# A change to a kernel

A Trainium2 kernel in raw Bass. Each change is traced through the code before it is run; then its result is given, and at the end why.

## The inputs

From the reference program:

~~~python
D_MODEL = 1024
BATCH = 1
SEQ = 256
DEPTH = 1
GDN_HEADS = 8
GDN_DK = 128
GDN_DV = 128
GDN_CONV = 4
GDN_CHUNK = 64
NSA_HEADS = 8
NSA_GROUPS = 2
NSA_DH = 128
CMP_BLOCK = 32
CMP_STRIDE = 16
CMP_HIDDEN = 256
SEL_BLOCK = 64
SEL_TOPN = 16
WINDOW = 512
NSA_Q_BLOCK = 32
FORCE_BONUS = 1000.0
REL_BUCKETS = 32
REL_MAX_DIST = 1024
FFN_HIDDEN = ((8 * D_MODEL + 3 * 256 - 1) // (3 * 256)) * 256
NORM_EPS = 1e-6
GDN_QK_W = GDN_HEADS * GDN_DK
GDN_V_W = GDN_HEADS * GDN_DV
NSA_W = NSA_HEADS * NSA_DH
NSA_KV_W = NSA_GROUPS * NSA_DH
IN_SPLITS = (GDN_QK_W, GDN_QK_W, GDN_V_W, GDN_V_W, GDN_HEADS, GDN_HEADS,
             NSA_W, 6 * NSA_KV_W, 3 * NSA_HEADS, 2 * D_MODEL)
IN_WIDTH = sum(IN_SPLITS)
kernel_name = "hybrid_gdn_nsa_gated_merge_swiglu"
_drawn_inputs = setup_inputs
def setup_inputs(seed: int = 0) -> dict:
    key = jax.random.key(seed)
    ks = jax.random.split(key, 21)
    L = DEPTH
    f32 = jnp.float32
    def nrm(k, shape, scale):
        return jax.random.normal(k, shape, f32) * scale
    dt = jnp.exp(jax.random.uniform(ks[5], (L, GDN_HEADS), f32, math.log(1e-3), math.log(1e-1)))
    return {
        "x": nrm(ks[0], (BATCH, SEQ, D_MODEL), 1.0),
        "norm1_w": 1.0 + nrm(ks[1], (L, D_MODEL), 0.02),
        "w_in": nrm(ks[2], (L, D_MODEL, IN_WIDTH), D_MODEL ** -0.5),
        "conv_w": nrm(ks[3], (L, GDN_CONV, 2 * GDN_QK_W + GDN_V_W), GDN_CONV ** -0.5),
        "a_log": jnp.log(jax.random.uniform(ks[4], (L, GDN_HEADS), f32, 1.0, 16.0)),
        "dt_bias": dt + jnp.log(-jnp.expm1(-dt)),
        "gdn_norm_w": 1.0 + nrm(ks[6], (L, GDN_DV), 0.02),
        "cmp_pe": nrm(ks[7], (L, 2, CMP_BLOCK, NSA_DH), 0.02),
        "cmp_w1": nrm(ks[8], (L, 2, CMP_BLOCK * NSA_DH, CMP_HIDDEN), (CMP_BLOCK * NSA_DH) ** -0.5),
        "cmp_w2": nrm(ks[9], (L, 2, CMP_HIDDEN, NSA_DH), CMP_HIDDEN ** -0.5),
        "q_norm_w": 1.0 + nrm(ks[10], (L, NSA_DH), 0.02),
        "k_norm_w": 1.0 + nrm(ks[11], (L, 3, NSA_DH), 0.02),
        "rel_bias": nrm(ks[12], (REL_BUCKETS, NSA_HEADS), 0.5),
        "w_proj_a": nrm(ks[13], (L, GDN_V_W, D_MODEL), GDN_V_W ** -0.5),
        "w_proj_b": nrm(ks[14], (L, NSA_W, D_MODEL), NSA_W ** -0.5),
        "w_out": nrm(ks[15], (L, D_MODEL, D_MODEL), D_MODEL ** -0.5),
        "norm2_w": 1.0 + nrm(ks[16], (L, D_MODEL), 0.02),
        "w_gate": nrm(ks[17], (L, D_MODEL, FFN_HIDDEN), D_MODEL ** -0.5),
        "w_up": nrm(ks[18], (L, D_MODEL, FFN_HIDDEN), D_MODEL ** -0.5),
        "w_down": nrm(ks[19], (L, FFN_HIDDEN, D_MODEL), FFN_HIDDEN ** -0.5),
    }
def setup_inputs(seed=0):
    import zlib
    import numpy as np
    out = dict(_drawn_inputs(seed))
    spreads = {}
    factors = {'norm1_w': 4.28,
     'gdn_norm_w': 8.0,
     'cmp_pe': 43.521,
     'q_norm_w': 8.0,
     'k_norm_w': 8.0,
     'norm2_w': 13.517,
     'rel_bias': 4.98}
    for name, (base, spread) in spreads.items():
        noise = np.random.default_rng([zlib.crc32(name.encode()), seed]).standard_normal(out[name].shape)
        drawn = base * np.exp(spread * noise) if base else spread * noise
        out[name] = jnp.asarray(drawn.astype(out[name].dtype))
    for name, factor in factors.items():
        out[name] = (out[name] * factor).astype(out[name].dtype)
    return out
~~~

## The kernel

This version passes the check below. Parts that the changes do not touch are left out, as marked.

~~~python
import math
from contextlib import ExitStack
import concourse.bass as bass
import numpy as np
from concourse import mybir
D_MODEL, SEQ = 1024, 256
HEADS, DH = 8, 128
GROUPS = 2
CMP_BLOCK, CMP_STRIDE, CMP_HIDDEN = 32, 16, 256
NCMP = SEQ // CMP_STRIDE - CMP_BLOCK // CMP_STRIDE + 1
CONV = 4
REL_BUCKETS, REL_MAX_DIST = 32, 1024
FFN = ((8 * D_MODEL + 3 * 256 - 1) // (3 * 256)) * 256
EPS = 1e-6
P = 128
TT = SEQ // P
KT = D_MODEL // P
CW = 256
LEVELS = int(math.log2(P))
NEG = -1e30
GQ, GK, GV, GZ = (i * D_MODEL for i in range(4))
GA = 4 * D_MODEL
NQ = GA + 2 * HEADS
NKV = NQ + D_MODEL
KV_W = GROUPS * DH
NGATE = NKV + 6 * KV_W
MGATE = NGATE + 3 * HEADS
NSMALL = 2 * HEADS + 3 * HEADS
ROW_N1, ROW_N2, ROW_GDN, ROW_QN, ROW_KN, ROW_PE = 0, KT, 2 * KT, 2 * KT + 1, 2 * KT + 2, 2 * KT + 5
NROWS = ROW_PE + 2 * CMP_BLOCK
# ... lines 31 to 46 left out
CHUNKS = weight_chunks()
AT = {k: n for n, k in enumerate(CHUNKS)}
TOKEN_MAJOR = ("ks", "vs", "kw", "vw", "wo")
NO_BANK = ("cmpk", "cmpv", "dn", "gu")
COPIED = ("gk", "gq", "gv", "nq", "ks", "vs", "kw", "vw", "kc", "vc")
UNSPLIT = ("cmpk", "cmpv")
BANK_USE, COPY_NO = {}, {}
# ... lines 54 to 58 left out
BANK_USER = {u: n for n, u in BANK_USE.items()}
SPLIT = [n for n, (k, _) in enumerate(CHUNKS) if k not in UNSPLIT]
SPLIT_NO = {n: s for s, n in enumerate(SPLIT)}
LAST_OF_KIND = (("pb", 3),)
SUB = 16
NSUB = P // SUB
FIRST_LEVEL = int(math.log2(SUB))
STAGES = ["row", "kt", "vt", "knT", "gram", "kq"]
# ... lines 67 to 69 left out
NB = 4
GRING = 3
RSQ_A, RSQ_B = 0.703952253, 2.38924456
RSQ_C = 1.0 / (RSQ_A * 3.0 / 8.0) ** 2
def stage_use(name, b):
    return NB * STAGES.index(name) + b
FIRST_STAGE_SLOT = AT["gv", 3] + 1
UNITS = [(h, t) for h in range(HEADS) for t in range(TT)]
FIRST_UNIT = 2 * AT["gz", 2] + 1
STAGE_AT = {("kc", 0, 1): "row", ("vc", 0, 0): "kt", ("vc", 0, 1): "vt", ("cmpk", 0, 0): "knT", ("cmpk", 0, 1): "gram", ("cmpk", 1, 0): "kq",
            ("cmpv", 0, 0): "X4", ("vs", 0, 0): "Y4", ("vs", 0, 1): "T4", ("cmpv", 1, 0): "X5", ("vw", 0, 0): "Y5", ("vw", 0, 1): "T5",
            ("cmpv", 2, 0): "X6", ("gz", 0, 0): "Z6", ("gz", 0, 1): "w0", ("cmpv", 3, 0): "s1", ("gz", 1, 0): "v1", ("gz", 1, 1): "o1"}
def slot_stages(n, half):
    where = CHUNKS[n] + (half,) if n < len(CHUNKS) else None
    return [STAGE_AT[where]] if where in STAGE_AT else []
EARLY_SPLIT = {AT["nq", 1]: AT["nq", 2], AT["nq", 3]: AT["ks", 0], AT["kw", 0]: AT["vs", 0],
               AT["vs", 0]: AT["vw", 0], AT["vw", 0]: AT["gz", 0], AT["gz", 0]: AT["gz", 1]}
LATE_IN_SLOT = (AT["vs", 0], AT["vw", 0], AT["gz", 0])
TAIL = range(AT["gz", 2], AT["pa", 3])
def slot_splits(n):
    if n - 1 in TAIL:
        return []
    if n in EARLY_SPLIT:
        return [EARLY_SPLIT[n]]
    return [] if n + 1 in EARLY_SPLIT.values() else [n + 1]
def slot_solves(n, half):
    return (n, half) == (AT["nq", 2], 0)
W2_K, TURN_KC, TURN_KS, LOGITS_C, TURN_KW, TURN_LC, TURN_PC, W2_V = range(8)
MISC_SLOTS = {W2_K: (AT["kw", 0], 0), TURN_KC: (AT["vs", 0], 0), TURN_KS: (AT["vs", 0], 1), LOGITS_C: (AT["cmpv", 1], 1),
              TURN_KW: (AT["vw", 0], 0), TURN_LC: (AT["vw", 0], 1), TURN_PC: (AT["gz", 0], 1), W2_V: (AT["gz", 3], 0)}
SOFTMAX_C = (AT["cmpv", 2], 0)
TURN_O = {(AT["mga", 0], 0): [0, 1], (AT["mga", 0], 1): [2], (AT["mga", 1], 0): [3]}
SPLIT_YA = {(AT["mga", 0], 1): [0, 1], (AT["mga", 1], 0): [2], (AT["mga", 1], 1): [3]}
def slot_misc(n, half):
    return [m for m, where in MISC_SLOTS.items() if where == (n, half)]
def slot_units(n, half):
    i = 2 * n + half - FIRST_UNIT
    return [i] if 0 <= i < len(UNITS) + 3 else []
def hybrid_block(nc, x, norm1_w, w_in, conv_w, a_log, dt_bias, gdn_norm_w, cmp_pe, cmp_w1, cmp_w2,
# ... lines 109 to 111 left out
    ALU, ACT, AX = mybir.AluOpType, mybir.ActivationFunctionType, mybir.AxisListType
    ctx = ExitStack()
    with ctx:
        KB = 1024
        base = 16512
        cursor = [base]
        def at(name, addr, shape, dt=f32):
            return nc.alloc_sbuf_tensor_at(name, shape, dt, offset=addr)
        def take(nbytes):
            a = cursor[0]
            cursor[0] += (nbytes + 31) // 32 * 32
            return a
        def own(name, shape, dt=f32):
            n = int(np.prod(shape[1:])) * (1 if dt == u8 else 4)
            return at(name, take(n), shape, dt)
        NRAW, NSPL = 3, 2
        raw = [own(f"raw{i}", [P, KT, CW]) for i in range(NRAW)]
        w_hi = [own(f"w_hi{i}", [P, KT, CW], f32r) for i in range(NSPL)]
# ... lines 130 to 143 left out
        def ar(i, name, shape=(P, 16, P), dt=f32, off=0):
            return at(name, arena + i * 8 * KB + off, list(shape), dt)
# ... lines 146 to 201 left out
        cols_a = ar(8, "cols_a", (P, CONV * 24), off=512)
        levels = own("levels", [P, 2 * LEVELS, P], u8)
        onehot = at("onehot", sc_at + 2560, [REL_BUCKETS + 1, 384])
        relb = own("relb", [REL_BUCKETS + 1, HEADS])
        bias_v = at("bias_v", pt_at + 2560, [HEADS, 384])
        cols_b = own("cols_b", [P, NROWS])
# ... lines 208 to 217 left out
        wk = own("wk", [P, 3])
        zw = own("zw", [P, 1])
# ... lines 220 to 223 left out
        ps = [ctx.enter_context(nc.psum_tensor(f"ps{i}", [P, 512], f32)) for i in range(8)]
        stream_ps = ps[0:2]
        gdn_ps = ps[2:5]
        log_ps, pt_ps, pv_ps = ps[5], ps[6], ps[7]
        def sem(name):
            return ctx.enter_context(nc.semaphore(name))
        raw_in = [sem(f"raw_in{i}") for i in range(NRAW)]
        hi_done, lo_done = sem("hi_done"), sem("lo_done")
        first_hi, first_lo = sem("first_hi"), sem("first_lo")
        rstd_ready = sem("rstd_ready")
        half_done = sem("half_done")
        copied = sem("copied")
        x_in, vec_in, ident_in, const_in, levels_in, small_in, misc_in = sem("x_in"), sem("vec_in"), sem("ident_in"), sem("const_in"), sem("levels_in"), sem("small_in"), sem("misc_in")
        bias_out, bias_in = sem("bias_out"), sem("bias_in")
        csum_mm, csum_out, csum_tr = sem("csum_mm"), sem("csum_out"), sem("csum_tr")
# ... lines 239 to 241 left out
        pre_pe, pre_dve, pre_act = sem("pre_pe"), sem("pre_dve"), sem("pre_act")
# ... lines 243 to 267 left out
        gside, uside = sem("gside"), sem("uside")
        x1_rstd, rows_mm, rows_out, dn_last = sem("x1_rstd"), sem("rows_mm"), sem("rows_out"), sem("dn_last")
        x1_done, gsum_done, usum_done, sg_done, gu_done, g_hi_done, g_lo_done, fin = (sem(n) for n in (
            "x1_done", "gsum_done", "usum_done", "sg_done", "gu_done", "g_hi_done", "g_lo_done", "fin"))
        def wait_lo(eng, s):
            if s == 0:
                eng.wait_ge(first_lo, 2)
            else:
                eng.wait_ge(lo_done, s)
        def wait_bank(eng, n):
            kind, i = CHUNKS[n]
            if kind == "gu":
                if i == 0:
                    eng.wait_ge(x1_done, 3)
                elif i >= 2:
                    eng.wait_ge(usum_done, i - 1)
            if n not in BANK_USE or BANK_USE[n] < 2:
                return
            m = BANK_USER[BANK_USE[n] - 2]
            kind, i = CHUNKS[m]
            if kind in COPIED:
                eng.wait_ge(copied, COPY_NO[m] + 1)
            elif kind in ("mga", "mgb"):
                eng.wait_ge(mg_done, i + 1 + (4 if kind == "mgb" else 0))
            else:
                eng.wait_ge({"gz": zs_done, "pa": pa_done, "pb": pb_read, "wo": x1_done}[kind], i + 1)
        def gu_banks(i):
            first = 2 * (i % 2)
            return (ps[first + 1], ps[first]) if BANK_USE[AT["wo", 3]] % 2 == 0 else (ps[first], ps[first + 1])
        def chunk_source(n):
            kind, i = CHUNKS[n]
            wide = lambda w, c: w.rearrange("(k p) n -> p k n", p=P)[:, :, c:c + CW]
            first = {"gk": GK, "gq": GQ, "gv": GV, "gz": GZ, "nq": NQ, "kc": NKV, "vc": NKV + KV_W, "ks": NKV + 2 * KV_W,
                     "vs": NKV + 3 * KV_W, "kw": NKV + 4 * KV_W, "vw": NKV + 5 * KV_W, "mga": MGATE, "mgb": MGATE + D_MODEL}
            if kind in first:
                return [(slice(0, CW), wide(w_in[0], first[kind] + i * CW))]
            if kind in ("pa", "pb", "wo"):
                return [(slice(0, CW), wide({"pa": w_proj_a, "pb": w_proj_b, "wo": w_out}[kind][0], i * CW))]
            if kind in ("cmpk", "cmpv"):
                w = cmp_w1[0, 0 if kind == "cmpk" else 1].rearrange("(j p) n -> p j n", p=P)
                return [(slice(0, CW), w[:, i * KT:(i + 1) * KT, :])]
            if kind == "gu":
                return [(slice(0, P), w_gate[0].rearrange("(k p) n -> p k n", p=P)[:, :, i * P:(i + 1) * P]),
                        (slice(P, CW), w_up[0].rearrange("(k p) n -> p k n", p=P)[:, :, i * P:(i + 1) * P])]
            return [(None, w_down[0].rearrange("(k p) n -> p k n", p=P)[:, 2 * i:2 * i + 2, :])]
        def tap(k, a, j):
            tile_no = {0: 8, 1: 0, 2: 16}[k // 4] + 2 * (k % 4) + a
            return cols_a[:, j * 24 + tile_no:j * 24 + tile_no + 1]
        def loads_before(n):
            return sum(len(chunk_source(m)) for m in range(n % NRAW, n + 1, NRAW))
        def wait_use(eng, name, b):
            u = stage_use(name, b)
            eng.wait_ge(g_out[u % GRING], u // GRING + 1)
        def level_columns(name):
            return {f"X{LEVELS - 1}": slice(0, P // 2), f"Z{LEVELS - 1}": slice(P // 2, P)}.get(name, slice(0, P))
        def level_tiles(l):
            s = 2 << l
            if l < LEVELS - 1:
                return [(slice(s * d, s * d + s),) * 2 for d in range(P // s)]
            return [(slice(0, P // 2), slice(P // 2, P))]
        def problems(t, b):
            return t[:, 4 * b:4 * b + 4, :]
        def window(c, r, g):
            dst = flat[:].rearrange("p j (g n) -> p j g n", g=GROUPS)[:, 16 * r:16 * r + 16, g, 0:NCMP]
            src = cmp_raw[:, c, g, :].rearrange("p (n j) -> p j n", j=CMP_STRIDE)[:, :, r:r + NCMP]
            e = cols_b[:, ROW_PE + c * CMP_BLOCK + r * 16:ROW_PE + c * CMP_BLOCK + (r + 1) * 16]
            return dst, src, e.unsqueeze(2).to_broadcast([P, 16, NCMP])
        def pcol(name, b):
            return col[name][:, 2 * b:2 * b + 2, :].rearrange("p h t -> p (h t)")
        def wide_col(name, b):
            return pcol(name, b).unsqueeze(2).to_broadcast([P, 4, P])
        block = ctx.enter_context(nc.Block())
        @block.sync
        def _(sp):
            sp.dma_start(x_sb[:], x[0].rearrange("(t p) d -> p t d", p=P)).then_inc(x_in, 16)
            sp.dma_start(ident[:], c_ident).then_inc(ident_in, 16)
            def load_chunk(n):
                if n >= NRAW:
                    m = n - NRAW
                    if m in SPLIT_NO:
                        sp.wait_ge(hi_done, SPLIT_NO[m] + 1)
                        wait_lo(sp, SPLIT_NO[m])
                    else:
                        sp.wait_ge(half_done, 2 * m + 2)
                for where, src in chunk_source(n):
                    r = raw[n % NRAW]
                    dst = r[:, :, where] if where is not None else r[:].rearrange("p k c -> p (k c)").rearrange("p (k c) -> p k c", k=2)
                    sp.dma_start(dst, src).then_inc(raw_in[n % NRAW], 16)
            load_chunk(0)
            sp.wait_ge(vec_in, 112)
            load_chunk(1)
            sp.dma_start(upper[:], c_upper).then_inc(const_in, 16)
            sp.dma_start(negmask[:], c_negmask).then_inc(const_in, 16)
            load_chunk(2)
            wi = w_in[0].rearrange("(k p) n -> p k n", p=P)
            sp.dma_start(wsm[:, :, 0:2 * HEADS], wi[:, :, GA:GA + 2 * HEADS]).then_inc(small_in, 16)
            sp.dma_start(wsm[:, :, 2 * HEADS:], wi[:, :, NGATE:NGATE + 3 * HEADS]).then_inc(small_in, 16)
            for n in range(3, len(CHUNKS)):
                load_chunk(n)
            for i in range(4):
                sp.wait_ge(fin, i + 1)
                t, c = i // 2, i % 2
                sp.dma_start(out[0].rearrange("(t p) d -> p t d", p=P)[:, t, c * 512:(c + 1) * 512],
                             out_sb[:, t, c * 512:(c + 1) * 512]).then_inc(out_done, 16)
            sp.wait_ge(out_done, 64)
        @block.gpsimd
        def _(pool):
# ... lines 375 to 377 left out
            nc.gpsimd.memset(ones_nq[:], 1.0).then_inc(ones_set, 1)
            nc.gpsimd.memset(relb[:], 1.0).then_inc(relb_set, 1)
            pool.wait_ge(relb_set, 1)
            pool.dma_start(relb[0:REL_BUCKETS, :], rel_bias).then_inc(misc_in, 16)
            pool.dma_start(onehot[:], c_onehot).then_inc(misc_in, 16)
            pool.dma_start(rowvalid[:], c_rowvalid).then_inc(misc_in, 16)
            pool.dma_start(par[:, 0, :], a_log[0:1, :].to_broadcast([P, HEADS])).then_inc(misc_in, 16)
            pool.dma_start(par[:, 1, :], dt_bias[0:1, :].to_broadcast([P, HEADS])).then_inc(misc_in, 16)
            nc.gpsimd.memset(flat[:], 0.0).then_inc(flat_zero, 1)
            pool.wait_ge(hi_done, 1)
            nc.gpsimd.tensor_tensor(w_lo[0][:, KT // 2:, :], raw[0][:, KT // 2:, :], w_hi[0][:, KT // 2:, :].bitcast(f32),
                                    ALU.subtract).then_inc(first_lo, 1)
            for k in range(8):
                pool.wait_ge(conv_done, k + 1)
                if k == 4:
                    pool.wait_ge(csum_mm, 1)
                src = (kT if k < 4 else qT)[:, 4 * (k % 4):4 * (k % 4) + 4, :]
                nc.gpsimd.tensor_tensor(csq[k % 4][:].rearrange("p a (t c) -> p (a t) c", t=TT), src, src, ALU.mult).then_inc(conv_sq, 1)
# ... lines 396 to 398 left out
            pool.wait_ge(ident_in, 16)
            pool.wait_ge(pre_dve, 3)
            pool.dma_start(bias_rows, bias_v[:].unsqueeze(1).to_broadcast([HEADS, 32, 384])).then_inc(bias_out, 16)
            for b in range(NB):
                pool.wait_ge(et_ready, b + 1)
# ... lines 404 to 411 left out
            for a in range(4):
                pool.dma_start(bias_g[32 * a:32 * a + 32, :, :],
                               bass.AP(bias_rows.tensor, P - 1 - 32 * a, [[383, 32], [384 * 32, HEADS], [1, SEQ]])).then_inc(bias_in, 16)
            pool.dma_start(cmp2[:], cmp_w2[0].rearrange("c (k p) d -> p c k d", p=P)).then_inc(cmp2_in, 16)
            nc.gpsimd.memset(Db[:], 0.0).then_inc(d_init, 1)
# ... lines 417 to 440 left out
            def scale_o(b):
                pool.wait_ge(of_ready, 1)
                nc.gpsimd.tensor_tensor(problems(kT, b), problems(kT, b), wide_col("of", b), ALU.mult).then_inc(on_ready, 1)
            def scale_probs(j):
                w = P * (UNITS[j][1] + 1)
                c2 = slice(2 * (j % 3), 2 * (j % 3) + 2)
                pool.wait_ge(fac_ready, j + 1)
                nc.gpsimd.tensor_tensor(sc[j % 3][:, :, 0:w], sc[j % 3][:, :, 0:w], scol["fac"][:, c2].unsqueeze(2).to_broadcast([P, 2, w]),
                                        ALU.mult).then_inc(p_done, 1)
# ... lines 450 to 458 left out
        def _(act):
            count = [0]
            def link(ins):
                count[0] += 1
                ins.then_inc(act_step, 1)
                act.wait_ge(act_step, count[0])
            act.dma_start(rows_a[:], conv_w[0].rearrange("j (c p) -> (j c) p", p=P)).then_inc(vec_in, 16)
            act.dma_start(rows_b[ROW_N1:ROW_N1 + KT, :], norm1_w[0].rearrange("(k p) -> k p", p=P)).then_inc(vec_in, 16)
            act.dma_start(rows_b[ROW_N2:ROW_N2 + KT, :], norm2_w[0].rearrange("(k p) -> k p", p=P)).then_inc(vec_in, 16)
            act.dma_start(rows_b[ROW_GDN:ROW_GDN + 1, :], gdn_norm_w).then_inc(vec_in, 16)
            act.dma_start(rows_b[ROW_QN:ROW_QN + 1, :], q_norm_w).then_inc(vec_in, 16)
            act.dma_start(rows_b[ROW_KN:ROW_KN + 3, :], k_norm_w[0]).then_inc(vec_in, 16)
            act.dma_start(rows_b[ROW_PE:NROWS, :], cmp_pe[0].rearrange("c j d -> (c j) d")).then_inc(vec_in, 16)
            def split_hi(n):
                if n not in SPLIT_NO:
                    return
                s = SPLIT_NO[n]
                act.wait_ge(raw_in[n % NRAW], 16 * loads_before(n))
                if s >= NSPL:
                    act.wait_ge(half_done, 2 * SPLIT[s - NSPL] + 2)
                nc.scalar.activation(w_hi[s % NSPL][:], raw[n % NRAW][:], ACT.Copy).then_inc(hi_done, 1)
            act.wait_ge(ones_set, 1)
            nc.scalar.activation(warm[:], ones[:, 0:1], ACT.Exp)
            act.wait_ge(x_in, 16)
            nc.scalar.activation(xn_sb[:, 0, :], x_sb[:, 0, :], ACT.Square, accum_out=scol["x"][:, 0:1]).then_inc(xss, 1)
            act.wait_ge(rstd_ready, 1)
            nc.scalar.activation(xn_sb[:, 1, :], x_sb[:, 1, :], ACT.Copy, scale=scol["x"][:, 5:6]).then_inc(xn_done, 1)
            act.wait_ge(raw_in[0], 16)
            nc.scalar.activation(w_hi[0][:, 0:KT // 2, :], raw[0][:, 0:KT // 2, :], ACT.Copy).then_inc(first_hi, 1)
            nc.scalar.activation(w_hi[0][:, KT // 2:, :], raw[0][:, KT // 2:, :], ACT.Copy).then_inc(hi_done, 1)
            for k in range(KT):
                act.wait_ge(tr_ready, k // 2 + 1)
                if k == 0:
                    act.wait_ge(pre_dve, 2)
                nc.scalar.activation(h_hi[:, k, :], ps[2 + k // 2][:, (k % 2) * SEQ:(k % 2 + 1) * SEQ], ACT.Copy,
                                     scale=cols_b[:, ROW_N1 + k:ROW_N1 + k + 1]).then_inc(h_hi_done, 1)
            def small_split():
                act.wait_ge(small_in, 32)
                nc.scalar.activation(wsm_hi[:], wsm[:], ACT.Copy).then_inc(pre_act, 1)
            def small_out():
                act.wait_ge(pre_pe, 4)
                nc.scalar.activation(small_ch[:], ps[7][0:NSMALL, 0:SEQ], ACT.Copy).then_inc(small_raw, 1)
            def small_gates():
                act.wait_ge(cols_ready, 1)
                link(nc.scalar.activation(col["t0"][:], col["t0"][:], ACT.Exp))
                act.wait_ge(misc_in, 80)
                nc.scalar.activation(par[:, 0, :], par[:, 0, :], ACT.Exp)
                nc.scalar.activation(col["t0"][:], col["t0"][:], ACT.Ln, bias=ones[:, 0:1]).then_inc(pre_act, 1)
            def decay_factors():
                act.wait_ge(cols_ready, 2)
                nc.scalar.activation(col["eg"][:], col["gc"][:], ACT.Exp)
                nc.scalar.activation(col["kf"][:], col["gl"][:], ACT.Exp)
                nc.scalar.activation(col["beta"][:], small[:, :, HEADS:2 * HEADS].rearrange("p t h -> p h t"), ACT.Tanh, scale=0.5)
                nc.scalar.activation(gates[:], small[:, :, 2 * HEADS:], ACT.Tanh, scale=0.5).then_inc(pre_act, 1)
            def evacuate(n):
                kind, i = CHUNKS[n]
# ... lines 515 to 529 left out
                act.wait_ge(half_done, 2 * n + 2)
                if kind in ("gk", "gq", "gv"):
                    k = {"gk": 0, "gq": 4, "gv": 8}[kind] + i
                    if k >= 2:
                        act.wait_ge(conv_done, k - 1)
                    else:
                        act.wait_ge(pre_dve, 1)
                    nc.scalar.activation(cin[k % 2][:, :, CONV - 1:CONV - 1 + SEQ], bank, ACT.Copy)
                    for a in range(2):
                        ins = nc.scalar.activation(cacc[k % 2][:, a, :], bank[:, a, :], ACT.Copy, scale=tap(k, a, CONV - 1))
                    ins.then_inc(copied, 1)
                elif kind == "gz":
                    if i == 0:
# ... lines 543 to 585 left out
            def conv_step(k):
                    act.wait_ge(conv_acc, k + 1)
                    dst = (kT, qT, vT)[k // 4][:, 4 * (k % 4):4 * (k % 4) + 4, :]
                    nc.scalar.activation(dst, cacc[k % 2][:].rearrange("p a (t c) -> p (a t) c", t=TT), ACT.Silu).then_inc(conv_done, 1)
# ... lines 590 to 620 left out
            def misc(m):
                if m in (TURN_KS, TURN_KW):
# ... lines 623 to 625 left out
                    nc.scalar.activation(dst, log_ps[:].rearrange("p (t g c) -> p t g c", t=TT, g=GROUPS), ACT.Copy,
                                         scale=wk[:, 1 + j:2 + j]).then_inc(m_out, 1)
                elif m == TURN_KC:
                    act.wait_ge(m_pe, m + 1)
# ... lines 630 to 648 left out
            def hidden(c):
                act.wait_ge(hid_mm, c + 1)
                nc.scalar.activation(hid[:, c, :, :].rearrange("p a m -> p (a m)"), ps[6][:, CW:CW + 64], ACT.Tanh, scale=0.5).then_inc(hid_th, 1)
# ... lines 652 to 673 left out
            def second_norm(i):
                act.wait_ge(tr_ready, 4 + i + 1)
                for k in (2 * i, 2 * i + 1):
                    nc.scalar.activation(h_hi[:, k, :], ps[2 + k // 2][:, (k % 2) * SEQ:(k % 2 + 1) * SEQ], ACT.Copy,
                                         scale=cols_b[:, ROW_N2 + k:ROW_N2 + k + 1]).then_inc(h_hi_done, 1)
            for n in range(len(CHUNKS) + 1):
# ... lines 680 to 734 left out
                if n == AT["pa", 0]:
                    act.wait_ge(g_mm, NB * len(STAGES))
                    act.dma_start(x1[:], x[0].rearrange("(t p) d -> p t d", p=P)).then_inc(xres_in, 16)
                if n == AT["mgb", 0]:
                    act.wait_ge(v_out, len(UNITS))
                    for b in range(NB):
                        nc.scalar.activation(yb_hi[:, 2 * b:2 * b + 2, :], nqT[:, 2 * b:2 * b + 2, :], ACT.Copy).then_inc(yb_hi_done, 1)
        @block.vector
        def _(dve):
            count = [0]
            def link(ins):
                count[0] += 1
                ins.then_inc(dve_step, 1)
                dve.wait_ge(dve_step, count[0])
            def split_lo(n):
                if n not in SPLIT_NO:
                    return
                s = SPLIT_NO[n]
                dve.wait_ge(raw_in[n % NRAW], 16 * loads_before(n))
                dve.wait_ge(hi_done, s + 1)
                nc.vector.tensor_tensor(w_lo[s % NSPL][:], raw[n % NRAW][:], w_hi[s % NSPL][:].bitcast(f32),
                                        ALU.subtract).then_inc(lo_done, 1)
            def rsqrt(y, xx, u, done=None):
                link(nc.vector.tensor_scalar(u.bitcast(i32), xx.bitcast(i32), 1, None, ALU.logical_shift_right))
                link(nc.vector.tensor_scalar(y.bitcast(i32), u.bitcast(i32), -1, 0x5F1FFFF9, ALU.mult, ALU.add))
# ... lines 760 to 770 left out
            def radicand(dst, sums, scale, eps, after=1.0):
                return nc.vector.tensor_scalar(dst, sums, scale * RSQ_C / after ** 2, eps * RSQ_C / after ** 2, ALU.mult, ALU.add)
            def h_low(before, row, tiles=range(KT)):
                for k in tiles:
                    dve.wait_ge(h_hi_done, before + 2 * (k // 2) + 2)
                    nc.vector.scalar_tensor_tensor(h_lo[:, k, :], ps[2 + k // 2][:, (k % 2) * SEQ:(k % 2 + 1) * SEQ],
                                                   cols_b[:, row + k:row + k + 1], h_hi[:, k, :].bitcast(f32),
                                                   ALU.mult, ALU.subtract).then_inc(h_lo_done, 1)
            nc.vector.memset(cin[0][:, :, 0:3], 0.0)
            nc.vector.memset(cin[1][:, :, 0:3], 0.0).then_inc(pre_dve, 1)
            dve.wait_ge(x_in, 16)
            nc.vector.tensor_tensor_reduce(xn_sb[:, 1, :], x_sb[:, 1, :], x_sb[:, 1, :], 1.0, 0.0, ALU.mult, ALU.add,
                                           accum_out=scol["x"][:, 1:2]).then_inc(xss, 1)
            dve.wait_ge(xss, TT)
            link(radicand(scol["x"][:, 2:4], scol["x"][:, 0:2], 1.0 / D_MODEL, EPS))
            rsqrt(scol["x"][:, 4:6], scol["x"][:, 2:4], scol["x"][:, 6:8], rstd_ready)
            dve.wait_ge(rstd_ready, 1)
            nc.vector.tensor_scalar(xn_sb[:, 0, :], x_sb[:, 0, :], scol["x"][:, 4:5], None, ALU.mult).then_inc(xn_done, 1)
            dve.wait_ge(pre_pe, 2)
            link(nc.vector.tensor_copy(cols_a[:], ps[7][:, 0:CONV * 24]))
            nc.vector.tensor_copy(cols_b[:], ps[7][:, P:P + NROWS]).then_inc(pre_dve, 1)
            dve.wait_ge(pre_dve, 2)
            link(nc.vector.tensor_scalar(wk[:], cols_b[:, ROW_KN:ROW_KN + 3], cols_b[:, ROW_QN:ROW_QN + 1], DH ** -0.5, ALU.mult, ALU.mult))
            link(nc.vector.tensor_scalar(zw[:], cols_b[:, ROW_GDN:ROW_GDN + 1], 0.5, None, ALU.mult))
            dve.wait_ge(raw_in[0], 16)
            dve.wait_ge(first_hi, 1)
            nc.vector.tensor_tensor(w_lo[0][:, 0:KT // 2, :], raw[0][:, 0:KT // 2, :], w_hi[0][:, 0:KT // 2, :].bitcast(f32),
                                    ALU.subtract).then_inc(first_lo, 1)
            h_low(0, ROW_N1)
            dve.wait_ge(pre_pe, 3)
            nc.vector.tensor_copy(bias_v[:], ps[6][0:HEADS, 0:384]).then_inc(pre_dve, 1)
            def small_split():
                dve.wait_ge(pre_act, 1)
                nc.vector.tensor_tensor(wsm_lo[:], wsm[:], wsm_hi[:].bitcast(f32), ALU.subtract).then_inc(pre_dve, 1)
            def small_columns():
                dve.wait_ge(small_mm, 1)
                link(nc.vector.tensor_copy(small[:].rearrange("p t c -> p (t c)"), ps[7][:, 256:256 + TT * NSMALL]))
                dve.wait_ge(misc_in, 80)
                a = small[:, :, 0:HEADS].rearrange("p t h -> p h t")
                link(nc.vector.tensor_tensor(col["t1"][:], a, par[:, 1, :].unsqueeze(2).to_broadcast([P, HEADS, TT]), ALU.add))
                link(nc.vector.tensor_scalar(col["t2"][:], col["t1"][:], -1.0, None, ALU.mult))
                nc.vector.tensor_tensor(col["t0"][:], col["t1"][:], col["t2"][:], ALU.min).then_inc(cols_ready, 1)
                link(nc.vector.tensor_scalar(col["t1"][:], col["t1"][:], 0.0, None, ALU.max))
            def small_gates():
                dve.wait_ge(pre_act, 2)
                link(nc.vector.tensor_tensor(col["t1"][:], col["t1"][:], col["t0"][:], ALU.add))
                nc.vector.scalar_tensor_tensor(col["g"][:], col["t1"][:], -1.0, par[:, 0, :].unsqueeze(2).to_broadcast([P, HEADS, TT]), ALU.mult, ALU.mult).then_inc(pre_dve, 1)
            def decay_factors():
                dve.wait_ge(pre_pe, 5)
                link(nc.vector.tensor_copy(col["gc"][:].rearrange("p h t -> p (h t)"), ps[7][:, 384:400]))
                nc.vector.tensor_tensor(col["gl"][:].rearrange("p h t -> p (h t)"), ps[7][:, 400:416],
                                        col["gc"][:].rearrange("p h t -> p (h t)"), ALU.subtract).then_inc(cols_ready, 1)
            def stage_columns():
                dve.wait_ge(pre_act, 3)
                link(nc.vector.tensor_scalar(col["beta"][:], col["beta"][:], 0.5, 0.5, ALU.mult, ALU.add))
                nc.vector.tensor_tensor(col["gl"][:, :, 1], col["eg"][:, :, 1], col["rq"][:, :, 1], ALU.mult).then_inc(stage_cols, 1)
                nc.vector.scalar_tensor_tensor(col["nbeta"][:], col["beta"][:], -1.0, col["rk"][:], ALU.mult, ALU.mult).then_inc(stage_cols, 1)
                nc.vector.tensor_tensor(col["kf"][:, :, 1], col["beta"][:, :, 1], col["eg"][:, :, 1], ALU.mult).then_inc(stage_cols, 1)
                link(nc.vector.tensor_scalar(gates[:], gates[:], 0.5, 0.5, ALU.mult, ALU.add))
# ... lines 830 to 844 left out
            def of_heads(bank):
                return bank[:].rearrange("p (a t c x) -> p a t c x", a=2, t=TT, c=4)[:, :, :, :, 0]
            def by_chunk(name):
                return col[name][:].rearrange("p (c a) t -> p a t c", a=2)
# ... lines 849 to 890 left out
            def turn_o(b):
                u = stage_use("ot", b)
                dve.wait_ge(g_mm, u + 1)
                dve.wait_ge(zs_done, b + 1)
                b4 = gdn_ps[u % GRING][:].rearrange("p (q c) -> p q c", q=4)
                z = zsT[:, 2 * b:2 * b + 2, :].rearrange("p h (t c) -> p (h t) c", t=TT)
                nc.vector.scalar_tensor_tensor(z, b4, zw[:], z, ALU.mult, ALU.mult).then_inc(ot_done, 1)
            def output_sums():
                for b in range(NB):
                    dve.wait_ge(ss_ready, b + 1)
                    ins = nc.vector.tensor_reduce(pcol("ss", b), problems(kn, b), AX.X, ALU.add)
                link(ins)
            def output_factor():
                f = lambda n: col[n][:].rearrange("p h t -> p (h t)")
                link(radicand(f("t1"), f("ss"), 1.0 / DH, EPS))
                rsqrt(f("of"), f("t1"), f("t2"), of_ready)
# ... lines 907 to 938 left out
            def keys(j):
                dve.wait_ge(key_in, j + 1)
                link(nc.vector.tensor_reduce(ksum[:, 4 * j:4 * j + 4], sc[j][:].rearrange("p a (b d) -> p (a b) d", d=DH), AX.X, ALU.add))
                link(radicand(kr[:, 4 * j:4 * j + 4], ksum[:, 4 * j:4 * j + 4], 1.0 / DH, EPS))
                rsqrt(scol["c"][:, 4 * j:4 * j + 4], kr[:, 4 * j:4 * j + 4], scol["d"][:, 0:4])
                nc.vector.tensor_tensor(key_tok[:, j, :, :], key_tok[:, j, :, :],
                                        scol["c"][:, 4 * j:4 * j + 4].unsqueeze(2).to_broadcast([P, 4, DH]), ALU.mult).then_inc(key_n, 1)
            def flatten():
                dve.wait_ge(copied, COPY_NO[AT["vc", 0]] + 1)
                dve.wait_ge(half_done, 2 * AT["cmpk", 3] + 2)
                for r in range(2):
                    for g in range(GROUPS):
                        dst, src, e = window(1, r, g)
                        nc.vector.tensor_tensor(dst, src, e, ALU.add).then_inc(flat_done, 1)
            def hidden(c):
                dve.wait_ge(hid_th, c + 1)
                f = hid[:, c, :, :].rearrange("p a m -> p (a m)")
                link(nc.vector.scalar_tensor_tensor(f, f, 1.0, ps[6][:, CW:CW + 64], ALU.add, ALU.mult))
                nc.vector.tensor_scalar(hid[:, c, :, :], hid[:, c, :, :], 0.5, None, ALU.mult).then_inc(hid_done, 1)
# ... lines 958 to 983 left out
            def softmax_c():
                    valid = pc[:, :, :, 0:NCMP]
                    dve.wait_ge(pc_e, 1)
                    link(nc.vector.tensor_reduce(pcs[:], valid, AX.X, ALU.add))
                    link(nc.vector.reciprocal(pcs[:], pcs[:]))
                    by_t = pcs[:].rearrange("p (a t) c -> p t a c", t=TT)
                    link(nc.vector.tensor_scalar(by_t[:, 0], by_t[:, 0], rowvalid[:], None, ALU.mult))
                    g0 = gates[:].rearrange("p t (c a b) -> p t a c b", a=2, b=3)
                    for t in range(TT):
                        ins = nc.vector.tensor_tensor(by_t[:, t], by_t[:, t], g0[:, t, :, :, 0], ALU.mult)
                    link(ins)
                    nc.vector.tensor_tensor(valid, valid, pcs[:].unsqueeze(3).to_broadcast([P, 2 * TT, 4, NCMP]), ALU.mult).then_inc(m_out, 1)
# ... lines 996 to 1052 left out
            def evacuate_late(n):
                kind, i = CHUNKS[n]
                if kind == "pb":
                    dve.wait_ge(pb_read, i + 1)
                    nc.vector.tensor_tensor(mix[:, 2 * i:2 * i + 2, :], mix[:, 2 * i:2 * i + 2, :], pmix[:], ALU.add).then_inc(mix_done, 1)
                    dve.wait_ge(mix_hi_done, i + 1)
                    nc.vector.scalar_tensor_tensor(mix_lo[:, 2 * i:2 * i + 2, :], mix[:, 2 * i:2 * i + 2, :], 0.5,
                                                   mix_hi[:, 2 * i:2 * i + 2, :].bitcast(f32), ALU.mult, ALU.subtract).then_inc(mix_lo_done, 1)
                elif kind == "gu":
                    dve.wait_ge(g_hi_done, i + 1)
                    nc.vector.tensor_tensor(g_lo[i % 4][:], gu[i % 2][:], g_hi[i % 4][:].bitcast(f32), ALU.subtract).then_inc(g_lo_done, 1)
            for n in range(len(CHUNKS) + 1):
# ... lines 1065 to 1112 left out
                for half in range(2):
# ... lines 1114 to 1141 left out
                    for b in SPLIT_YA.get((n, half), []):
                        dve.wait_ge(ya_hi_done, b + 1)
                        nc.vector.tensor_tensor(ya_lo[:, 2 * b:2 * b + 2, :], zsT[:, 2 * b:2 * b + 2, :], ya_hi[:, 2 * b:2 * b + 2, :].bitcast(f32),
                                                ALU.subtract).then_inc(ya_lo_done, 1)
                    for i in slot_units(n, half):
                        unit(i)
# ... lines 1148 to 1153 left out
                if n == AT["mgb", 0]:
                    for b in range(NB):
                        dve.wait_ge(yb_hi_done, b + 1)
                        nc.vector.tensor_tensor(yb_lo[:, 2 * b:2 * b + 2, :], nqT[:, 2 * b:2 * b + 2, :], yb_hi[:, 2 * b:2 * b + 2, :].bitcast(f32), ALU.subtract).then_inc(yb_lo_done, 1)
            for i in range(4):
                if i < 3:
                    dve.wait_ge(dn_last, i + 1)
                else:
                    dve.wait_ge(half_done, 2 * len(CHUNKS))
                t, c = i // 2, i % 2
                nc.vector.scalar_tensor_tensor(out_sb[:, t, c * 512:(c + 1) * 512], ps[4 + i][:], scol["x"][:, 4 + t:5 + t],
                                               x1[:, t, c * 512:(c + 1) * 512], ALU.mult, ALU.add).then_inc(fin, 1)
        @block.tensor
        def _(pe):
            def three(pairs, bank, lhs, rhs, start, stop):
                (lh, ll), (rh, rl) = pairs
                pe.matmul(bank, lhs(lh), rhs(rh), start=start, stop=False)
                pe.matmul(bank, lhs(lh), rhs(rl), start=False, stop=False)
                return pe.matmul(bank, lhs(ll), rhs(rh), start=False, stop=stop)
            def transpose(o, i, n=P):
                return pe.transpose(o, i, ident[0:n, 0:n])
            def to_channels(src, tiles):
                for k in tiles:
                    for t in range(TT):
                        o = (k % 2) * SEQ + t * P
                        last = transpose(ps[2 + k // 2][:, o:o + P], src[:, t, k * P:(k + 1) * P])
                    if k % 2:
                        last.then_inc(tr_ready, 1)
# ... lines 1182 to 1184 left out
            pe.wait_ge(ident_in, 16)
            pe.wait_ge(vec_in, 112)
            transpose(ps[7][:, 0:CONV * 24], rows_a[:], CONV * 24).then_inc(pre_pe, 1)
            transpose(ps[7][:, P:P + NROWS], rows_b[:], NROWS).then_inc(pre_pe, 1)
            pe.wait_ge(xn_done, TT)
            to_channels(xn_sb, range(KT))
            pe.wait_ge(misc_in, 80)
            pe.matmul(ps[6][0:HEADS, 0:384], relb[:], onehot[:], start=True, stop=True).then_inc(pre_pe, 1)
            def small_columns():
                pe.wait_ge(pre_act, 1)
                pe.wait_ge(pre_dve, 4)
                for k in range(KT):
                    last = three(((wsm_hi, wsm_lo), (h_hi, h_lo)), ps[7][0:NSMALL, 0:SEQ],
                                 lambda a: a[:, k, :], lambda a: a[:, k, :], k == 0, k == KT - 1)
                last.then_inc(pre_pe, 1)
            def decay_columns():
                pe.wait_ge(const_in, 32)
                pe.wait_ge(pre_dve, 5)
                pe.wait_ge(ones_set, 2)
                for t in range(TT):
                    pe.matmul(ps[7][:, 384 + t:400:2], upper[:], col["g"][:, :, t], start=True, stop=True)
                    last = pe.matmul(ps[7][:, 400 + t:416:2], ones_sq[:], col["g"][:, :, t], start=True, stop=True)
                last.then_inc(pre_pe, 1)
            def half_chunk(n, half):
                kind, i = CHUNKS[n]
                if n in SPLIT_NO:
                    s = SPLIT_NO[n]
                    hi, lo = w_hi[s % NSPL], w_lo[s % NSPL]
                    if half == 0:
                        pe.wait_ge(hi_done, s + 1)
                        wait_lo(pe, s)
                        wait_bank(pe, n)
                elif half == 0:
                    pe.wait_ge(raw_in[n % NRAW], 16 * loads_before(n))
                acts, split = (h_hi, h_lo), None
                if kind == "pa":
# ... lines 1221 to 1252 left out
                    def row_tiles(part, tiles):
                        for k in tiles:
                            if i == 0 and part == 0:
                                pe.wait_ge(h_hi_done, KT + k + 1)
                                pe.wait_ge(h_lo_done, KT + k + 1)
                            cross = lambda stop: pe.matmul(banks[part][:], hi[:, k, part * P:(part + 1) * P], h_both[:, :, k, :], start=(k == 0), stop=stop)
                            if k == 0:
                                cross(False)
                            end = pe.matmul(banks[part][:, 0:SEQ], lo[:, k, part * P:(part + 1) * P], h_hi[:, k, :], start=False, stop=False)
                            if k > 0:
                                end = cross(k == KT - 1)
                        return end
# ... lines 1265 to 1272 left out
                    else:
                        last = row_tiles(1, (KT - 2, KT - 1))
                else:
                    bank = stream_ps[BANK_USE[n] % 2][:, half * SEQ:(half + 1) * SEQ]
                    for k in range(KT):
                        if n == 0 and half == 0:
                            pe.wait_ge(h_hi_done, k + 1)
                            pe.wait_ge(h_lo_done, k + 1)
                        if split and i == 0 and half == 0 and k % 2 == 0:
                            for parts in split:
                                pe.wait_ge(parts, k // 2 + 1)
                        if kind in TOKEN_MAJOR:
                            last = three((acts, (hi, lo)), bank, lambda a: a[:, k, half * P:(half + 1) * P], lambda a: a[:, k, :],
# ... lines 1286 to 1311 left out
            def gdn(name):
                for b in range(NB):
# ... lines 1314 to 1319 left out
                    if name == "row":
                        pe.wait_ge(pre_dve, 5)
                        if b == 0:
                            pe.wait_ge(rk_ready, 1)
# ... lines 1324 to 1388 left out
            def turn_o(b):
                u = stage_use("ot", b)
                if b == GRING:
                    pe.wait_ge(ot_done, 1)
                else:
                    pe.wait_ge(g_out[u % GRING], u // GRING)
                pe.wait_ge(on_ready, b + 1)
                for q in range(4):
                    last = transpose(gdn_ps[u % GRING][:, q * P:(q + 1) * P], problems(kT, b)[:, q, :])
                last.then_inc(g_mm, 1)
# ... lines 1399 to 1470 left out
                    last.then_inc(v_mm, 1)
            for n in range(len(CHUNKS)):
                kind, _ = CHUNKS[n]
                for half in range(2):
                    last = half_chunk(n, half)
                    last.then_inc(half_done, 1)
                    if n == 3 and half == 0:
                        small_columns()
                    if n == 3 and half == 1:
                        pe.wait_ge(small_raw, 1)
                        for t in range(TT):
                            last = transpose(ps[7][:, 256 + t * NSMALL:256 + (t + 1) * NSMALL], small_ch[:, t * P:(t + 1) * P], NSMALL)
                        last.then_inc(small_mm, 1)
# ... lines 1484 to 1527 left out
    onehot = np.zeros((REL_BUCKETS + 1, 384), np.float32)
    onehot[bucket, np.arange(384)] = 1.0
# ... lines 1530 to 1532 left out
INS = ["x", "norm1_w", "w_in", "conv_w", "a_log", "dt_bias", "gdn_norm_w", "cmp_pe", "cmp_w1", "cmp_w2", "q_norm_w", "k_norm_w",
       "rel_bias", "w_proj_a", "w_proj_b", "w_out", "norm2_w", "w_gate", "w_up", "w_down"]
def kernel(**inputs):
# ... lines 1536 to 1540 left out
    args = [nc.dram_tensor("in_" + n, a.shape, mybir.dt.from_np(a.dtype), kind="ExternalInput").ap() for n, a in arrays.items()]
    scratch = nc.dram_tensor("bias_rows", [HEADS, 32, 384], mybir.dt.float32, kind="Internal").ap()
    subs = [nc.dram_tensor(n, [P, SUB * SUB], mybir.dt.float32, kind="Internal").ap() for n in ("sub_a", "sub_d", "sub_dt")]
    out = nc.dram_tensor("out_0", [1, SEQ, D_MODEL], mybir.dt.float32, kind="ExternalOutput").ap()
# ... lines 1545 to 1548 left out
~~~

## The check

Each version is built for the chip and then run in the instruction-level simulator with its race detector on. The run must end, and the outputs must be finite and agree with the reference within bounds. A version can fail by a data race, a semaphore race, a deadlock, NaN or inf, wrong values, a read of memory that it has not written, or a refusal by the build. The simulator fills memory that was never written with NaN and refuses most reads of bytes that still belong to an earlier tile.

## Change 1, to the kernel above

~~~diff
--- before.py
+++ after.py
@@ -229,7 +229,8 @@
             return ctx.enter_context(nc.semaphore(name))
         raw_in = [sem(f"raw_in{i}") for i in range(NRAW)]
         hi_done, lo_done = sem("hi_done"), sem("lo_done")
-        first_hi, first_lo = sem("first_hi"), sem("first_lo")
+        first_hi, first_lo, second_lo = sem("first_hi"), sem("first_lo"), sem("second_lo")
+        raw_first = sem("raw_first")
         rstd_ready = sem("rstd_ready")
         half_done = sem("half_done")
         copied = sem("copied")
@@ -271,7 +272,8 @@
             "x1_done", "gsum_done", "usum_done", "sg_done", "gu_done", "g_hi_done", "g_lo_done", "fin"))
         def wait_lo(eng, s):
             if s == 0:
-                eng.wait_ge(first_lo, 2)
+                eng.wait_ge(first_lo, 1)
+                eng.wait_ge(second_lo, 1)
             else:
                 eng.wait_ge(lo_done, s)
         def wait_bank(eng, n):
@@ -353,7 +355,8 @@
                     r = raw[n % NRAW]
                     dst = r[:, :, where] if where is not None else r[:].rearrange("p k c -> p (k c)").rearrange("p (k c) -> p k c", k=2)
                     sp.dma_start(dst, src).then_inc(raw_in[n % NRAW], 16)
-            load_chunk(0)
+            for k, landed in ((slice(0, KT // 2), raw_first), (slice(KT // 2, KT), raw_in[0])):
+                sp.dma_start(raw[0][:, k, :], chunk_source(0)[0][1][:, k, :]).then_inc(landed, 16)
             sp.wait_ge(vec_in, 112)
             load_chunk(1)
             sp.dma_start(upper[:], c_upper).then_inc(const_in, 16)
@@ -386,7 +389,7 @@
             nc.gpsimd.memset(flat[:], 0.0).then_inc(flat_zero, 1)
             pool.wait_ge(hi_done, 1)
             nc.gpsimd.tensor_tensor(w_lo[0][:, KT // 2:, :], raw[0][:, KT // 2:, :], w_hi[0][:, KT // 2:, :].bitcast(f32),
-                                    ALU.subtract).then_inc(first_lo, 1)
+                                    ALU.subtract).then_inc(second_lo, 1)
             for k in range(8):
                 pool.wait_ge(conv_done, k + 1)
                 if k == 4:
@@ -481,10 +484,11 @@
             nc.scalar.activation(warm[:], ones[:, 0:1], ACT.Exp)
             act.wait_ge(x_in, 16)
             nc.scalar.activation(xn_sb[:, 0, :], x_sb[:, 0, :], ACT.Square, accum_out=scol["x"][:, 0:1]).then_inc(xss, 1)
+            act.wait_ge(raw_first, 16)
+            nc.scalar.activation(w_hi[0][:, 0:KT // 2, :], raw[0][:, 0:KT // 2, :], ACT.Copy).then_inc(first_hi, 1)
             act.wait_ge(rstd_ready, 1)
             nc.scalar.activation(xn_sb[:, 1, :], x_sb[:, 1, :], ACT.Copy, scale=scol["x"][:, 5:6]).then_inc(xn_done, 1)
             act.wait_ge(raw_in[0], 16)
-            nc.scalar.activation(w_hi[0][:, 0:KT // 2, :], raw[0][:, 0:KT // 2, :], ACT.Copy).then_inc(first_hi, 1)
             nc.scalar.activation(w_hi[0][:, KT // 2:, :], raw[0][:, KT // 2:, :], ACT.Copy).then_inc(hi_done, 1)
             for k in range(KT):
                 act.wait_ge(tr_ready, k // 2 + 1)
@@ -533,7 +537,7 @@
                     if k >= 2:
                         act.wait_ge(conv_done, k - 1)
                     else:
-                        act.wait_ge(pre_dve, 1)
+                        act.wait_ge(pre_dve, 3)
                     nc.scalar.activation(cin[k % 2][:, :, CONV - 1:CONV - 1 + SEQ], bank, ACT.Copy)
                     for a in range(2):
                         ins = nc.scalar.activation(cacc[k % 2][:, a, :], bank[:, a, :], ACT.Copy, scale=tap(k, a, CONV - 1))
@@ -787,16 +791,15 @@
             dve.wait_ge(rstd_ready, 1)
             nc.vector.tensor_scalar(xn_sb[:, 0, :], x_sb[:, 0, :], scol["x"][:, 4:5], None, ALU.mult).then_inc(xn_done, 1)
             dve.wait_ge(pre_pe, 2)
-            link(nc.vector.tensor_copy(cols_a[:], ps[7][:, 0:CONV * 24]))
             nc.vector.tensor_copy(cols_b[:], ps[7][:, P:P + NROWS]).then_inc(pre_dve, 1)
-            dve.wait_ge(pre_dve, 2)
-            link(nc.vector.tensor_scalar(wk[:], cols_b[:, ROW_KN:ROW_KN + 3], cols_b[:, ROW_QN:ROW_QN + 1], DH ** -0.5, ALU.mult, ALU.mult))
-            link(nc.vector.tensor_scalar(zw[:], cols_b[:, ROW_GDN:ROW_GDN + 1], 0.5, None, ALU.mult))
-            dve.wait_ge(raw_in[0], 16)
             dve.wait_ge(first_hi, 1)
             nc.vector.tensor_tensor(w_lo[0][:, 0:KT // 2, :], raw[0][:, 0:KT // 2, :], w_hi[0][:, 0:KT // 2, :].bitcast(f32),
                                     ALU.subtract).then_inc(first_lo, 1)
+            dve.wait_ge(pre_dve, 2)
             h_low(0, ROW_N1)
+            link(nc.vector.tensor_copy(cols_a[:], ps[7][:, 0:CONV * 24]))
+            link(nc.vector.tensor_scalar(wk[:], cols_b[:, ROW_KN:ROW_KN + 3], cols_b[:, ROW_QN:ROW_QN + 1], DH ** -0.5, ALU.mult, ALU.mult))
+            link(nc.vector.tensor_scalar(zw[:], cols_b[:, ROW_GDN:ROW_GDN + 1], 0.5, None, ALU.mult))
             dve.wait_ge(pre_pe, 3)
             nc.vector.tensor_copy(bias_v[:], ps[6][0:HEADS, 0:384]).then_inc(pre_dve, 1)
             def small_split():
@@ -1188,8 +1191,6 @@
             transpose(ps[7][:, P:P + NROWS], rows_b[:], NROWS).then_inc(pre_pe, 1)
             pe.wait_ge(xn_done, TT)
             to_channels(xn_sb, range(KT))
-            pe.wait_ge(misc_in, 80)
-            pe.matmul(ps[6][0:HEADS, 0:384], relb[:], onehot[:], start=True, stop=True).then_inc(pre_pe, 1)
             def small_columns():
                 pe.wait_ge(pre_act, 1)
                 pe.wait_ge(pre_dve, 4)
@@ -1210,7 +1211,7 @@
                 if n in SPLIT_NO:
                     s = SPLIT_NO[n]
                     hi, lo = w_hi[s % NSPL], w_lo[s % NSPL]
-                    if half == 0:
+                    if half == 0 and n > 0:
                         pe.wait_ge(hi_done, s + 1)
                         wait_lo(pe, s)
                         wait_bank(pe, n)
@@ -1276,6 +1277,12 @@
                     bank = stream_ps[BANK_USE[n] % 2][:, half * SEQ:(half + 1) * SEQ]
                     for k in range(KT):
                         if n == 0 and half == 0:
+                            if k == 0:
+                                pe.wait_ge(first_hi, 1)
+                                pe.wait_ge(first_lo, 1)
+                            if k == KT // 2:
+                                pe.wait_ge(hi_done, 1)
+                                pe.wait_ge(second_lo, 1)
                             pe.wait_ge(h_hi_done, k + 1)
                             pe.wait_ge(h_lo_done, k + 1)
                         if split and i == 0 and half == 0 and k % 2 == 0:
@@ -1474,6 +1481,9 @@
                 for half in range(2):
                     last = half_chunk(n, half)
                     last.then_inc(half_done, 1)
+                    if n == 0 and half == 0:
+                        pe.wait_ge(misc_in, 80)
+                        pe.matmul(ps[6][0:HEADS, 0:384], relb[:], onehot[:], start=True, stop=True).then_inc(pre_pe, 1)
                     if n == 3 and half == 0:
                         small_columns()
                     if n == 3 and half == 1:
~~~

### Trace

1. The hunks, in order.
   - Semaphores: `second_lo` and `raw_first` are added.
   - `wait_lo` for s = 0: `first_lo >= 2` becomes `first_lo >= 1` plus `second_lo >= 1`.
   - SP: chunk 0 is loaded as two DMAs, k 0..3 on `raw_first` and k 4..7 on `raw_in[0]`.
   - Pool: the upper subtraction increments `second_lo`.
   - ACT: the lower half copy into `w_hi[0]` moves up, behind `raw_first`.
   - ACT evacuation of conv chunks 0 and 1 waits `pre_dve` 3 instead of 1.
   - DVE: the `cols_a`, `wk` and `zw` instructions move behind `h_low`; the `raw_in[0]` wait goes; the `pre_dve` 2 wait moves.
   - PE: the bias matmul into `ps[6]` leaves the prologue.
   - PE: chunk 0 skips the `hi_done`, `wait_lo`, `wait_bank` group.
   - PE: chunk 0 waits at k = 0 and k = 4 instead.
   - PE: the bias matmul reappears after chunk 0, half 0.

2. Semaphores. Can different increments meet one wait? `first_lo` now has one producer, the DVE subtraction; `second_lo` has one, Pool; `raw_first` has one DMA of 16. The old `first_lo >= 2` counted two engines. Each new threshold names one event. No ambiguity here.

3. Split load. `chunk_source(0)[0][1]` is `w_in` as [128, 8, 256]; slicing k gives [128, 4, 256], the same shape as `raw[0][:, k, :]`. Together the slices 0:4 and 4:8 cover all eight tiles. `raw_in[0]` receives 16 for chunk 0, and chunk 3 expects `16 * loads_before(3)` = 32, so the count stands. DMA completion is not FIFO per issuing engine, as the Trainium skill's page "DMA: Bandwidth & Descriptors" states, so this review counts `raw_in[0] >= 16` for the second half only. Does anyone read the first half on that wait alone? ACT reads it after `act.wait_ge(raw_first, 16)`. DVE reads it after `first_hi`, incremented by the ACT copy that followed that wait. Pool reads only `KT // 2:` after `hi_done` 1, whose ACT copy followed `raw_in[0]`. Every reader has its own half's completion behind it.

4. Reuse of `raw[0]` by chunk 3. SP waits `hi_done >= 1`, then `wait_lo(sp, 0)`: `first_lo` 1 and `second_lo` 1. The DVE reader of the lower half completes with `first_lo`, the Pool reader of the upper with `second_lo`. The ACT reader of the lower half completed before `first_hi`, on which the DVE one depends; the ACT reader of the upper half is `hi_done`. All four reads end first. It also keeps chunk 3's increment of `raw_in[0]` behind ACT's wait for 16.

5. ACT order. Could the new `raw_first` wait block the norm? ACT has issued the Square with its `xss` increment before it. DVE needs `xss` 2, of which one is its own, and then produces `rstd_ready`. The SP DMA behind `raw_first` has no wait in front of it. So the wait ends and ACT goes on to `rstd_ready`. No cycle.

6. DVE order. After `pre_pe >= 2`, `cols_b` is copied and `pre_dve` becomes 2. Then `first_hi`, the lower subtraction, `pre_dve >= 2`, and `h_low`. `h_low` reads `cols_b`; same-engine order alone does not make that safe per the Trainium skill's VectorE page, but the wait `pre_dve >= 2` stands between, so the moved wait still protects it. ACT's own read of `cols_b` at k = 0 waits `pre_dve` 2. `h_low` for k = 0 needs `h_hi_done` 2, for k = 7 it needs 8; ACT supplies these from `tr_ready`, `pre_dve` 2 and earlier work, none of which needs anything after `h_low`.

7. `cols_a` arrives late: is it written before its first read? DVE copies `ps[7][:, 0:96]` after `h_low` under `link`, and only then copies `bias_v`, which takes `pre_dve` to 3. ACT's `tap(k, a, CONV - 1)` for k = 0 and 1 now waits `pre_dve` 3. The increments of `pre_dve` shown are all DVE: memset 1, `cols_b` 2, `bias_v` 3, so 3 cannot be met earlier. For k = 2 ACT has already passed that wait. The DVE taps follow the `link`. The old value 1 would have been too small; the raised threshold closes it. Part of the evacuation is left out, but the reads of `cols_a` printed are covered.

8. Do the source columns `ps[7][:, 0:96]` survive until then? The next printed writer of `ps[7]` is `small_columns` at n = 3, half 0, which waits `pre_dve >= 4`, after the `cols_a` copy in DVE order with its `link`. Between, PE writes `ps[2]`..`ps[5]`, the stream banks and `ps[6]`. So neither an overwrite nor a bank collision on `ps[7]` follows. Some arena lines are left out; `cols_a` had to stay intact from the earlier copy through the convs, so a writer in the gap would already have destroyed it.

9. PE chunk 0. `wait_bank(0)` returns without waiting, since use below 2 returns and `gk` is not `gu`. In half 0, k = 0 waits `first_hi` and `first_lo`: tiles 0..3 of `w_hi[0]` and `w_lo[0]` are final. At k = 3 no more is needed. At k = 4 it waits `hi_done` 1 and `second_lo` 1, covering tiles 4..7. Half 1 runs k = 0..7 after all of these on the same queue. Activations: `h_hi_done` and `h_lo_done` at k + 1, as before. Chunk 0 reaches this else branch, since the `n == 0` activation waits sit there.

10. Bias matmul. `pre_pe` order: transposes 1 and 2, bias 3 after half 0, `small_columns` 4 at n = 3. Order and thresholds agree. Could PE and DVE wait on each other? PE half 0 needs `h_lo_done` up to 8; DVE finishes `h_low` before it waits `pre_pe >= 3`. PE then needs `misc_in` 80, five Pool DMAs, issued before Pool waits `hi_done`; the three Pool lines left out stand ahead of them in both versions. ACT's `pre_dve` 3 needs PE only up to after half 0 of chunk 0, which waits on no evacuation. The chain PE, DVE, ACT runs one way.

11. `ps[6]` and its data. `onehot` shares bytes with `sc`, and `bias_v` with `pt`; their printed users come far later. PE reads `relb` and `onehot` after `misc_in` 80. DVE reads `ps[6]` after `pre_pe` 3. Conv evacuation now itself follows `bias_v`, so work behind `conv_done` stays after that read.

12. Removed waits. DVE lost `raw_in[0] >= 16`; its only dependent was the lower subtraction, ordered through `first_hi`. `wk` and `zw` remain linked and before `pre_dve` 3, as before.

13. Weighing. No step yields a fault. The riskiest access is ACT's read of `cols_a`, now copied late; `act.wait_ge(pre_dve, 3)` closes it. Next is PE starting on half of `w_hi[0]` and `w_lo[0]`, closed by the k = 0 and k = 4 waits. What remains is the left-out lines. The forecast is that the version passes.

Verdict before the run: it passes the check (chance of passing: 90 in 100).

### Result

The version passed the check.

## Why change 1 passed

A near version failed with a semaphore race:

~~~text
SemaphoreRace: Activation (I-629) waits for semaphore $100 raw_in0 >= 16, which can be met by SP (I-182) (incremented it to 16) and also by SP (I-183) (incremented it to 32): on hardware the wait may pass after either.
~~~

From that version to this one:

~~~diff
--- before.py
+++ after.py
@@ -231,4 +231,5 @@
         hi_done, lo_done = sem("hi_done"), sem("lo_done")
         first_hi, first_lo, second_lo = sem("first_hi"), sem("first_lo"), sem("second_lo")
+        raw_first = sem("raw_first")
         rstd_ready = sem("rstd_ready")
         half_done = sem("half_done")
@@ -316,5 +317,5 @@
             return cols_a[:, j * 24 + tile_no:j * 24 + tile_no + 1]
         def loads_before(n):
-            return sum(len(chunk_source(m)) for m in range(n % NRAW, n + 1, NRAW)) + (n % NRAW == 0)
+            return sum(len(chunk_source(m)) for m in range(n % NRAW, n + 1, NRAW))
         def wait_use(eng, name, b):
             u = stage_use(name, b)
@@ -355,6 +356,6 @@
                     dst = r[:, :, where] if where is not None else r[:].rearrange("p k c -> p (k c)").rearrange("p (k c) -> p k c", k=2)
                     sp.dma_start(dst, src).then_inc(raw_in[n % NRAW], 16)
-            for k in (slice(0, KT // 2), slice(KT // 2, KT)):
-                sp.dma_start(raw[0][:, k, :], chunk_source(0)[0][1][:, k, :]).then_inc(raw_in[0], 16)
+            for k, landed in ((slice(0, KT // 2), raw_first), (slice(KT // 2, KT), raw_in[0])):
+                sp.dma_start(raw[0][:, k, :], chunk_source(0)[0][1][:, k, :]).then_inc(landed, 16)
             sp.wait_ge(vec_in, 112)
             load_chunk(1)
@@ -484,9 +485,9 @@
             act.wait_ge(x_in, 16)
             nc.scalar.activation(xn_sb[:, 0, :], x_sb[:, 0, :], ACT.Square, accum_out=scol["x"][:, 0:1]).then_inc(xss, 1)
-            act.wait_ge(raw_in[0], 16)
+            act.wait_ge(raw_first, 16)
             nc.scalar.activation(w_hi[0][:, 0:KT // 2, :], raw[0][:, 0:KT // 2, :], ACT.Copy).then_inc(first_hi, 1)
             act.wait_ge(rstd_ready, 1)
             nc.scalar.activation(xn_sb[:, 1, :], x_sb[:, 1, :], ACT.Copy, scale=scol["x"][:, 5:6]).then_inc(xn_done, 1)
-            act.wait_ge(raw_in[0], 32)
+            act.wait_ge(raw_in[0], 16)
             nc.scalar.activation(w_hi[0][:, KT // 2:, :], raw[0][:, KT // 2:, :], ACT.Copy).then_inc(hi_done, 1)
             for k in range(KT):
@@ -792,5 +793,4 @@
             dve.wait_ge(pre_pe, 2)
             nc.vector.tensor_copy(cols_b[:], ps[7][:, P:P + NROWS]).then_inc(pre_dve, 1)
-            dve.wait_ge(raw_in[0], 16)
             dve.wait_ge(first_hi, 1)
             nc.vector.tensor_tensor(w_lo[0][:, 0:KT // 2, :], raw[0][:, 0:KT // 2, :], w_hi[0][:, 0:KT // 2, :].bitcast(f32),
~~~

The change lets ACT start on half of chunk 0, so the wait for that half needs a completion count that the other half's increment, which is not ordered against its own, cannot meet. The loop over `((slice(0, KT // 2), raw_first), (slice(KT // 2, KT), raw_in[0]))` gives each DMA its own semaphore. ACT reads tiles 0 to 3 after `act.wait_ge(raw_first, 16)` and tiles 4 to 7 after `act.wait_ge(raw_in[0], 16)`.

In the near version both DMAs increment `raw_in[0]`, and ACT waits on it for 16 before the lower half. The message names that wait, `raw_in0 >= 16`, and the two SP increments, I-182 to 16 and I-183 to 32: "on hardware the wait may pass after either". The deciding rule is in that message: a wait must not be one that an increment it does not count can meet, unless that increment is ordered after the wait or after the increments that the wait counts. The Trainium skill's DMA page gives the chip's ground: engines finish independently, and two DMAs in flight on one semaphore can fill each other's count, so 16 need not mean that the first half landed.

Splitting the semaphore also restores the counts: `raw_in[0]` takes 16 for chunk 0, so `loads_before(3)` is 2 and chunk 3 expects 32, without the near version's extra `(n % NRAW == 0)`. `first_lo` and `second_lo` likewise have one producer each.

The trace in hindsight. Steps 2 and 3 decided it: one DMA of 16 on `raw_first`, one on `raw_in[0]` for chunk 0, each half's readers behind its own semaphore, with 32 expected at chunk 3. Step 4 adds that chunk 3's increment cannot reach `raw_in[0]` before ACT's wait for 16 has passed, because SP first needs `hi_done`.

Steps 7, 8 and 10 leaned on lines left out: part of the evacuation, arena lines, three Pool lines. The pass settles in the simulator the doubts about late `cols_a`, the life of `ps[7]` and the order of PE, DVE and ACT. A run on a chip is not run.

To carry over. When one load is split into two DMAs that are consumed separately, check that every increment a wait does not count is ordered after the wait or after the increments it counts, and recount every later threshold on the shared semaphore.
